# A change to a kernel

A Trainium2 kernel in Tile. Each change is traced through the code before it is run; then its result is given, and at the end why.

## The inputs

From the reference program:

~~~python
D_MODEL = 1024
BATCH = 1
SEQ = 1024
DEPTH = 1
GRID_W = 64
CTX_LEN = 256
FOURIER_WIDTH = D_MODEL // 2
FOURIER_GROUPS = 4
FOURIER_GROUP_DIM = FOURIER_WIDTH // FOURIER_GROUPS
LRU_WIDTH = D_MODEL
LRU_HEADS = 8
LRU_HEAD_DIM = LRU_WIDTH // LRU_HEADS
LRU_CONV_W = 4
LRU_C = 8.0
N_DIR = 2
D_FF = 2816
N_MOD = 6
RMS_EPS = 1e-6
IN_WIDTH = FOURIER_WIDTH + 2 * LRU_WIDTH + 2 * D_MODEL
kernel_name = "fourier_rglru_convffn_hybrid_dit"
_drawn_inputs = setup_inputs
def setup_inputs(seed: int = 0) -> dict:
    key = jax.random.key(seed)
    ks = jax.random.split(key, 24)
    f32 = jnp.float32
    L, D, R, F = DEPTH, D_MODEL, LRU_WIDTH, FOURIER_WIDTH
    def nrm(k, shape, scale):
        return jax.random.normal(k, shape, f32) * scale
    a_target = jax.random.uniform(ks[12], (L, N_DIR, R), f32, 0.9, 0.999)
    sig = a_target ** (1.0 / LRU_C)
    lru_lambda = jnp.log(sig) - jnp.log1p(-sig)
    return {
        "x": nrm(ks[0], (BATCH, SEQ, D), 1.0),
        "c": nrm(ks[1], (BATCH, D), 1.0),
        "ctx": nrm(ks[2], (BATCH, CTX_LEN, D), 1.0),
        "c_ctx": nrm(ks[3], (D,), 1.0),
        "mod_w": nrm(ks[4], (L, D, N_MOD * D), 0.5 * D ** -0.5),
        "mod_b": nrm(ks[5], (L, N_MOD * D), 0.02),
        "norm1_g": 1.0 + nrm(ks[6], (L, D), 0.02),
        "norm2_g": 1.0 + nrm(ks[7], (L, D), 0.02),
        "w_in": nrm(ks[8], (L, D, IN_WIDTH), D ** -0.5),
        "lru_conv_w": nrm(ks[9], (L, LRU_CONV_W, R), LRU_CONV_W ** -0.5),
        "lru_conv_b": nrm(ks[10], (L, R), 0.02),
        "lru_ga_w": nrm(ks[11], (L, N_DIR, LRU_HEADS, LRU_HEAD_DIM, LRU_HEAD_DIM), LRU_HEAD_DIM ** -0.5),
        "lru_ga_b": nrm(ks[13], (L, N_DIR, R), 0.02),
        "lru_gx_w": nrm(ks[14], (L, N_DIR, LRU_HEADS, LRU_HEAD_DIM, LRU_HEAD_DIM), LRU_HEAD_DIM ** -0.5),
        "lru_gx_b": nrm(ks[15], (L, N_DIR, R), 0.02),
        "lru_lambda": lru_lambda,
        "w_fourier": nrm(ks[16], (L, F, D), F ** -0.5),
        "w_lru_out": nrm(ks[17], (L, R, D), R ** -0.5),
        "w_o": nrm(ks[18], (L, D, D), D ** -0.5),
        "ffn_w_up": nrm(ks[19], (L, D, 2 * D_FF), D ** -0.5),
        "ffn_conv_w": nrm(ks[20], (L, 3, 3, 2 * D_FF), 1.0 / 3.0),
        "ffn_conv_b": nrm(ks[21], (L, 2 * D_FF), 0.02),
        "ffn_w_down": nrm(ks[22], (L, D_FF, D), D_FF ** -0.5),
        "final_g": 1.0 + nrm(ks[23], (D,), 0.02),
    }
def setup_inputs(seed=0):
    import zlib
    import numpy as np
    out = dict(_drawn_inputs(seed))
    spreads = {}
    factors = {'ctx': 2.944,
     'norm1_g': 6.526,
     'norm2_g': 8.0,
     'lru_ga_b': 8.0,
     'lru_gx_b': 8.0,
     'ffn_conv_b': 8.0,
     'final_g': 2.915}
    for name, (base, spread) in spreads.items():
        noise = np.random.default_rng([zlib.crc32(name.encode()), seed]).standard_normal(out[name].shape)
        drawn = base * np.exp(spread * noise) if base else spread * noise
        out[name] = __import__('jax').numpy.asarray(drawn.astype(out[name].dtype))
    for name, factor in factors.items():
        out[name] = (out[name] * factor).astype(out[name].dtype)
    return out
~~~

## The kernel

This version passes the check below. Parts that the changes do not touch are left out, as marked.

~~~python
import math
from collections import deque
import numpy as np
import concourse.bass as bass
from concourse import mybir
F32 = mybir.dt.float32
F32R = mybir.dt.float32r
AF = mybir.ActivationFunctionType
OP = mybir.AluOpType
S, D, C = 1024, 1024, 256
KT = D // 128
GH, GW = 16, 64
FF = 2816
NP = FF // 128
# ... lines 15 to 19 left out
class Slots:
    def __init__(self, tc, pool):
        self.tc, self.pool = tc, pool
        self.wide = tc.alloc_tile_pool(name="wide", bufs=1)
        self.f4 = deque(f"a{i}" for i in range(N4))
        self.f5 = deque(f"b{i}" for i in range(N5))
# ... lines 26 to 29 left out
    def narrow(self):
# ... lines 31 to 33 left out
        self.f5 = deque(f"c{i}" for i in range(N4B))
# ... lines 35 to 60 left out
class Weight:
    def __init__(self, k, load, shape, scale=None, hi="act", lo="dve"):
        self.k, self._load, self.shape, self.scale = k, load, shape, scale
# ... lines 64 to 68 left out
    def prep(self):
        if self.scale is not None:
            self.k.nc.gpsimd.tensor_tensor(self.raw, self.raw, self.scale(), op=OP.mult)
# ... lines 72 to 82 left out
class K:
    def __init__(self, tc, pools, a):
        self.tc, self.nc = tc, tc.nc
        self.cp, self.sp, self.gp, self.dp = pools
# ... lines 87 to 90 left out
        self.U = {}
        self.q = []
        self.nl = self.np = self.ns = self.nu = 0
        self.jobs = deque((q, k) for q in (3, 4, 2, 5) for k in range(KT))
        self.loaded, self.ended = deque(), deque()
    def copy(self, eng, out, in_):
        if eng == "act":
            self.nc.scalar.activation(out, in_, AF.Copy)
        elif eng == "dve":
# ... lines 100 to 108 left out
    def ahead(self, nl, ns, reserve=0):
        room = self.sl.room_all if self.any_ else self.sl.room
        q = self.q
        while True:
# ... lines 113 to 115 left out
            elif self.nl < len(q) and self.nl < self.nu + nl and \
# ... lines 117 to 152 left out
    def setup(self):
# ... lines 154 to 179 left out
        fcw = a["ffn_conv_w"][0].rearrange("i j (r p) -> (i j r) p", p=128)
        blocks += [[("fcw", fcw[i * 99:(i + 1) * 99], 99)] for i in range(4)]
# ... lines 182 to 184 left out
        for bi, b in enumerate(blocks):
# ... lines 186 to 192 left out
            elif bi == 2:
                self.rest = self.cp.tile([128, 512], F32, name="rest")
                at = n
                col = self.rest[:, 0:n]
            else:
                col = self.rest[:, at:at + n]
# ... lines 199 to 201 left out
            for name, ap, r in b:
                if name == "fcw":
                    self.par.setdefault("fcw", []).append(col)
# ... lines 205 to 215 left out
        ps = self.sm()
# ... lines 217 to 219 left out
    def par_rest(self):
        ps = self.sm()
# ... lines 222 to 226 left out
        self.copy("act", self.rest[:, 0:o], ps[:, 0:o])
    def fcw(self, tap, tile):
        r = tap * 44 + tile
        return self.par["fcw"][r // 99][:, r % 99:r % 99 + 1]
# ... lines 231 to 239 left out
    def softplus(self):
# ... lines 241 to 248 left out
        nc.scalar.activation(e, e, AF.Exp, scale=-1.0)
# ... lines 250 to 268 left out
    def mod(self, depth=3):
        nc, sl = self.nc, self.sl
        if self.loaded:
            q, k, t = self.loaded.popleft()
            col = self.s[:, k, 0:1]
            if k == 0:
                self.acc = t
                nc.vector.tensor_scalar(t, t, col, None, op0=OP.mult)
            else:
                nc.vector.scalar_tensor_tensor(self.acc, t, col, self.acc, op0=OP.mult, op1=OP.add)
                sl.free(t)
            if k == KT - 1:
                if q == 2:
                    self.g1row = self.mod_row(q)
                elif q == 5:
                    self.g2row = self.mod_row(q)
                self.ended.append([q, self.acc, 19])
# ... lines 286 to 290 left out
    def mod_finish(self):
# ... lines 292 to 295 left out
        q, acc, n = self.ended[0]
        wide = q in (2, 5)
        if n == 6 and wide:
            self.parts = [self.sl.get([128, 1024], F32R, any_=True) for _ in range(2)]
            self.copy("act", self.parts[0], acc)
            self.sub("dve", self.parts[1], acc, self.parts[0].bitcast(F32))
        if n in (0, -9):
            (self.mod_bcast if wide else self.mod_sums)(q, self.parts if wide else acc, int(n < 0))
        if n == -9:
            self.ended.popleft()
            self.sl.free(acc, *(self.parts if wide else ()))
# ... lines 307 to 313 left out
    def mod_mm(self, ts):
        ps = self.sm()
# ... lines 316 to 321 left out
        row = self.gp.tile([128, 512], F32, name="rowbuf", tag="rb")
# ... lines 323 to 341 left out
    def mod_bcast(self, q, acc, h):
        nc = self.nc
        row = self.g1row if q == 2 else self.g2row
        e = slice(h * 512, h * 512 + 512)
        ps = self.sm()
        for i, x in enumerate(acc):
            nc.tensor.matmul(ps, self.ones, x[:, e], start=not i, stop=bool(i))
        nc.vector.tensor_tensor(row[:, e], ps, row[:, e], op=OP.add)
    def mod_sums(self, q, acc, h):
# ... lines 351 to 354 left out
        ps = self.sm()
        for i in range(4):
            o = (4 * h + i) * 128
            nc.tensor.transpose(ps[:, i * 128:(i + 1) * 128], acc[:, o:o + 128], self.ident)
# ... lines 359 to 367 left out
    def rstd(self, ss):
# ... lines 369 to 374 left out
        nc.scalar.activation(t, ss, AF.Sqrt, bias=self.eps, scale=1.0 / D)
        def rest():
# ... lines 377 to 388 left out
        return rest
    def start(self):
# ... lines 391 to 412 left out
        def scaled(ts, t0, r=None):
            r = (r or self.rstd(ss[:, t0:t0 + len(ts)]))()
            for i, x in enumerate(ts):
                if i == 3:
                    nc.scalar.activation(x, x, AF.Copy, scale=r[:, i:i + 1])
# ... lines 418 to 451 left out
        def norm(k, al, be):
            hi, lo = sl.get([128, S], F32R), sl.get([128, S], F32R)
            f = sl.get([128, S], any_=True)
            nc.scalar.activation(hi, xT[k], AF.Identity, bias=be, scale=al)
# ... lines 456 to 542 left out
        ps = self.big()
# ... lines 544 to 556 left out
    def w_gate(self, j):
        nc, a = self.nc, self.a
        kk = self
        class G:
            small = True
            def load(s):
                s.raw = kk.gp.tile([128, 4, 128], F32, name="graw", tag="graw")
                nc.sync.dma_start(s.raw[:, 0:2, :], a["lru_ga_w"][0, :, j].rearrange("d p f -> p d f"))
                nc.sync.dma_start(s.raw[:, 2:4, :], a["lru_gx_w"][0, :, j].rearrange("d p f -> p d f"))
            def split(s):
                s.hi = kk.gp.tile([128, 4, 128], F32R, name="ghi", tag="ghi")
                s.lo = kk.gp.tile([128, 4, 128], F32R, name="glo", tag="glo")
# ... lines 569 to 575 left out
    def w_rows(self, ap, k, scale, lo="pool"):
        nc = self.nc
        w = Weight(self, lambda t: nc.sync.dma_start(t, ap[k * 128:(k + 1) * 128, :]), [128, 1024],
                   scale=scale, hi="act", lo=lo)
# ... lines 580 to 587 left out
        q.append(self.w_cols(win, GR, hi="act", lo="pool"))
        q.append(self.w_cols(win, LX, hi="dve", lo="pool"))
# ... lines 590 to 604 left out
    def proj(self, w, ps, chunks=(0, 1), ks=range(KT)):
# ... lines 606 to 626 left out
    def conv1(self, j, u, z, n):
# ... lines 628 to 630 left out
        nc.scalar.activation(u, z, AF.Identity, bias=self.par["cb"][:, j:j + 1], scale=tap[2])
# ... lines 632 to 640 left out
    def gates(self, j, U):
        nc, sl = self.nc, self.sl
        w = self.use(reserve=1)
        u, uh, ul = U
# ... lines 645 to 673 left out
        sl.free(*U)
        return out
    def decay(self, j, RI, U):
        nc, sl = self.nc, self.sl
        c = [slice(d * 8 + j, d * 8 + j + 1) for d in range(2)]
        ta = []
        for d in range(2):
            t = sl.get([128, C + S], big=True)
            nc.scalar.activation(t, RI[d][0], AF.Tanh, scale=self.c4[:, c[d]])
            ta.append(t)
        for d in range(2):
            nc.scalar.activation(RI[d][0], RI[d][0], AF.Exp, scale=self.cm8[:, c[d]])
        U = self.usplit(U) if U is not None else None
# ... lines 687 to 698 left out
        return ta, U
    def zy(self, j):
        w = self.use(reserve=1)
        ps = self.big()
# ... lines 703 to 706 left out
    def lru(self):
        nc, sl = self.nc, self.sl
        self.p = []
        u, ps = self.zx(0)
        self.conv1(0, u[:, C:], ps, S)
        U = self.usplit(u)
        for j in range(8):
# ... lines 714 to 719 left out
            RI = self.gates(j, U)
# ... lines 721 to 727 left out
            (hf, hb), U = self.decay(j, RI, u)
# ... lines 729 to 768 left out
    def fold(self, k):
# ... lines 770 to 775 left out
        e = self.gp.tile([128, H + 2], F32, name="fe", tag="ghi")
        o = self.gp.tile([128, H], F32, name="fo", tag="glo")
# ... lines 778 to 793 left out
        self.U[k] = hi, lo
        yield
    def fourier(self):
# ... lines 797 to 800 left out
        tc_ = self.gp.tile([128, 128], F32, name="tc_", tag="graw")
# ... lines 802 to 813 left out
        def w_load(k):
            wraw[k] = self.gp.tile([128, 4, 128], F32, name="wraw", tag="rb")
# ... lines 816 to 829 left out
        def project(k, U):
            hi, lo = U
# ... lines 832 to 834 left out
            for n in range(4):
                ev, od = bank[n][:, :, 0:66], bank[n][:, :, 64:128]
                e, o = slice(n * 128, n * 128 + 128), slice(H + n * 128, H + n * 128 + 128)
                calls += [(od, hi[:, o], oh, first, False), (od, hi[:, o], ol, False, False),
                          *([(ev[:, :, c], hi[:, e], eh[:, :, c], False, False) for c in (slice(0, 64), slice(64, 66))]
# ... lines 840 to 845 left out
            sl.free(*U)
        sf = []
        def gate(j, between=(), nl=3, ns=2, reserve=0):
# ... lines 849 to 861 left out
        self.U = {}
# ... lines 863 to 875 left out
        def evacuate():
            nonlocal vn, alt
            sl.free(*wk)
            vm.extend(self.gp.tile([2, 348], F32R, name="vm", tag=t) for t in ("ghi", "glo"))
            for x in vm:
                nc.gpsimd.memset(x[:, 252:].bitcast(F32), 0.0)
            alt = self.gp.tile([2, 258], F32R, name="alt", tag="rb")
# ... lines 883 to 919 left out
        for j in range(1, 5):
            k = 2 * j - 2
            project(k, self.U.pop(k))
            at = []
            if j < 4:
                at += [*((i, self.mod) for i in (4, 13, 22, 31, 40)),
                       (0, lambda: step(k + 2, k + 3)), (9, lambda: transform(k + 2)), (8, lambda: step(k + 2)),
                       (23, lambda: project(k + 1, self.U.pop(k + 1))), (24, lambda: step(k + 3)),
# ... lines 928 to 930 left out
            else:
                at += [(11, lambda: project(k + 1, self.U.pop(k + 1))), (11, evacuate), (1, lambda: self.mod(2)), (6, lambda: self.mod(2))]
            gate(j, at, *(((3, 2), (3, 2), (2, 2), (2, 1))[j - 1]))
        COLS = (0, 258), (258, 514), (514, 770), (770, 1026)
        def position(ps, i, m, lhs, mids=None):
            c = slice(*COLS[i])
# ... lines 937 to 939 left out
            for x in mids or ():
                nc.tensor.matmul(ps, x, alt, start=False, stop=x is mids[-1])
# ... lines 942 to 967 left out
        def single():
# ... lines 969 to 975 left out
            b = slice(32, 64)
# ... lines 977 to 991 left out
        def weights(c):
            b = slice(0, 126)
# ... lines 994 to 1005 left out
            for x in (r, e):
# ... lines 1007 to 1011 left out
                if x is r:
# ... lines 1013 to 1016 left out
        def weights_n():
# ... lines 1018 to 1021 left out
            b = slice(64, 96)
# ... lines 1023 to 1025 left out
        def release(k):
# ... lines 1027 to 1029 left out
            elif k == 2:
                weights_n()
            elif k in (3, 5):
# ... lines 1033 to 1036 left out
        def fmm(j, od, ea, eb):
            (eh, el), (oh, ol) = wf[j // 4]
            o = slice(j % 4 * 128, j % 4 * 128 + 128)
            p = slice(0, 126)
            A, B = slice(0, Q), slice(Q, H + 2)
# ... lines 1042 to 1046 left out
            n = slice(j * 128, j * 128 + 128)
# ... lines 1048 to 1052 left out
        def merge(j, ps, pb):
            od, ea, eb = ps[:, 0:H], ps[:, H:H + Q], pb
            f = sl.get([128, S], any_=True)
            e = self.gp.tile([128, H], F32, name="even", tag=("ghi", "glo")[j % 2])
# ... lines 1057 to 1064 left out
            def rest():
# ... lines 1066 to 1074 left out
            return rest
        rest = None
        self.ws = []
        self.ahead(3, 1)
        for j in range(8):
# ... lines 1080 to 1085 left out
            last, rest = rest, merge(j, ps, pb)
            if last is not None:
# ... lines 1088 to 1098 left out
        rest()
    def omm(self, t, ps, ks=range(KT)):
# ... lines 1101 to 1106 left out
    def out_proj(self):
# ... lines 1108 to 1112 left out
        self.x1 = [self.dp.tile([128, 1024], F32, name=f"x1_{t}") for t in range(8)]
# ... lines 1114 to 1123 left out
        def post(t, ps):
# ... lines 1125 to 1129 left out
            def rest():
                nc.vector.tensor_scalar(n, x[t], r(), None, op0=OP.mult)
                nc.sync.dma_start(self.x1[t], x[t])
                sl.free(x[t])
            return rest
# ... lines 1135 to 1138 left out
        def split(name, k, f, eng, hi=None):
            h, l = [self.B[name][i][k // 2][:, k % 2, :] for i in range(2)]
            if hi is None:
# ... lines 1142 to 1149 left out
        def turn0(k):
# ... lines 1151 to 1161 left out
            split("B21" if k > 3 else "B11", kp, f, "dve",
                  lambda h: nc.scalar.activation(h, ps, AF.Identity, bias=sh, scale=sc))
# ... lines 1164 to 1171 left out
        def scale1(kp, bank):
            st[kp] = sl.get([128, 2, 512], any_=True)
            for i, k in enumerate((kp, kp + 4)):
                nc.scalar.activation(st[kp][:, i], bank[:, i * 512:i * 512 + 512], AF.Identity,
                                     bias=self.sh2[:, k:k + 1], scale=self.a2[:, k:k + 1])
        def sums1(kp):
            f12, f22 = st[kp][:, 0], st[kp][:, 1]
            f11, f21 = f0[kp][:, 0], f0[kp][:, 1]
            t2 = self.gp.tile([128, 512], F32, name="t2", tag=("graw", "rb")[kp % 2])
# ... lines 1181 to 1201 left out
        rest = []
# ... lines 1203 to 1206 left out
        for t in range(8):
# ... lines 1208 to 1215 left out
            for i, f in enumerate(mm):
                f()
                if i == (5 if t < 3 else 17) and rest:
                    rest.pop()()
# ... lines 1220 to 1228 left out
            rest.append(post(t, ps))
            if t == 7:
                sl.free(self.g1row)
                rest.pop()()
# ... lines 1233 to 1241 left out
        banks = [self.U[n]["v"] for n in range(2)]
# ... lines 1243 to 1246 left out
        scale1(0, banks[0])
        scale1(1, banks[1])
        self.up_product(1, 0)
        low = sums1(0)
        turn1(2, banks[0])
        scale1(2, banks[0])
        for kp in range(1, 4):
            low2 = sums1(kp)
            low()
            low = low2
            if kp == 1:
                turn1(3, banks[1])
                scale1(3, banks[1])
                self.up_product(1, 2)
        low()
        for n in range(2):
            self.up_touch(n, "v0")
    PRODUCTS = (("A11", "B11", "a0"), ("S2", "T2", "a1"), ("A12", "B21", "a0"), ("S1", "T1", "v1"),
                ("S4", "B22", "a1"), ("S3", "T3", "v0"), ("A22", "T4", "v0"))
    def up_load(self, n):
        sl, w = self.sl, self.a["ffn_w_up_b"]
        u = self.U[n] = {"w": {}}
        for name, b in (("rg", n), ("rv", NP + n)):
            u[name] = sl.get([128, 1024], any_=True)
            self.nc.sync.dma_start(u[name], w[b])
    def up_sums(self, n, which=(0, 1, 2)):
        p, u = self.nc.gpsimd, self.U[n]
        L, R = slice(0, 512), slice(512, 1024)
        rg, rv = u["rg"], u["rv"]
        if 0 in which:
            u["x"] = self.sl.get([128, 1024], any_=True)
            p.tensor_tensor(u["x"][:, L], rg[:, L], rv[:, L], op=OP.subtract)
        if 1 in which:
            p.tensor_tensor(rv[:, L], rv[:, L], rv[:, R], op=OP.add)
        if 2 in which:
            p.tensor_tensor(u["x"][:, R], rv[:, R], u["x"][:, L], op=OP.subtract)
    def up_split(self, n, i):
        sl, u = self.sl, self.U[n]
        L, R = slice(0, 512), slice(512, 1024)
        name = self.PRODUCTS[i][0]
        t, e = {"A11": ("rg", L), "S1": ("rv", L), "S2": ("x", R), "A12": ("rg", R), "S3": ("x", L), "S4": ("rg", R),
                "A22": ("rv", R)}[name]
        src = u[t][:, e]
        w = u["w"][name] = sl.get([128, 2, 512], F32R, any_=True)
        self.copy("act", w[:, 0], src)
        self.sub("pool", w[:, 1], src, w[:, 0].bitcast(F32))
        if name == "A12":
            self.nc.gpsimd.tensor_tensor(src, src, u["x"][:, R], op=OP.subtract)
        if i == 5:
            sl.free(u["x"])
        if i == 4:
            sl.free(u["rg"])
        if i in (3, 6):
            u["both"] = u.get("both", 0) + 1
            if u["both"] == 2:
                sl.free(u["rv"])
    def up_banks(self, n):
        u = self.U[n]
        u["g"], u["v"] = [self.pp.tile([128, 1024], F32, name=x, tag="up", bufs=4) for x in ("ug", "uv")]
    def bank(self, n, b):
        t = self.U[n]["g" if b[0] == "a" else "v"]
        return t[:, 512:] if b[1] == "1" else t[:, 0:512]
    def up_touch(self, n, b):
        x = self.B["B11"][0][0][:, 0, :]
        self.nc.tensor.matmul(self.bank(n, b), x[:, 0:128], x, start=True, stop=True)
    def up_product(self, n, i):
        nc, u = self.nc, self.U[n]
        name, form, b = self.PRODUCTS[i]
        w, (bh, bl) = u["w"].pop(name), self.B[form]
        o = self.bank(n, b)
        fresh = i in (0, 3)
        for k in range(4):
            hi, lo = [w[:, j, k * 128:(k + 1) * 128] for j in range(2)]
            h, l = [x[k // 2][:, k % 2, :] for x in (bh, bl)]
            for m, (x, y) in enumerate(((hi, h), (hi, l), (lo, h))):
                first = fresh and k == 0 and m == 0
                nc.tensor.matmul(o, x, y, start=first, stop=k == 3 and m == 2, skip_group_check=not fresh)
        self.sl.free(w)
        if i == 0:
            self.copy("act", self.bank(n, "a1"), o)
# ... lines 1327 to 1350 stand in the diff
                    continue
# ... lines 1352 to 1365 stand in the diff
        self.sl.free(u["ga"])
        del self.U[n]
    def taps(self, n, x, count):
        t = self.U[n][x]
        for _ in range(min(count, len(t))):
            t.popleft()()
    def ffn(self):
        sl = self.sl
        self.G = [self.dp.tile([128, 1024], F32, name=f"G{n}") for n in range(NP)]
        last = NP - 1
        todo = deque([(0, 4), (0, 5), (0, 6), (1, 1), (1, 3), (1, 4), (1, 5), (1, 6)])
        self.down_plan()
        for n in range(NP):
            if n > 1:
                self.up_banks(n)
            if n + 2 < NP and n:
                self.up_load(n + 2)
            for m, i in [(n, 0), (n - 1, 6)] + [(n, i) for i in range(1, 6)]:
                if m >= 0 and not (n < 2 and i in (0, 2)):
                    if n == 0 or n == 1 and todo:
                        for _ in range(2 if n == 0 else 1):
                            if todo:
                                self.up_split(*todo.popleft())
                    self.up_product(m, i)
                    if m == last:
                        self.up_free(i)
                if n == 0:
                    if i == 3:
                        self.up_load(2)
                    if i == 4:
                        self.up_join(0, "g")
                        self.up_conv(0, "g")
                    continue
                if n + 1 < NP:
                    if n == 1 and i == 0:
                        self.up_sums(2)
                    self.up_split(n + 1, i)
                if n + 2 < NP and i in (3, 4, 5):
                    self.up_sums(n + 2, [i - 3])
                if i == 0:
                    self.taps(n - 1, "gt", 8)
                elif i == 6:
                    self.up_conv(n - 1, "v")
                elif i == 2 and n > 1:
                    self.glu(n - 2)
                elif i == 3:
                    self.taps(n - 1, "vt", 5)
                elif i == 4:
                    self.gelu(n - 1)
                    self.up_join(n, "g")
                    self.up_conv(n, "g")
                    self.taps(n - 1, "vt", 8)
            if n < last:
                self.up_join(n, "v")
        self.down()
    def up_free(self, i):
        for x in self.B[self.PRODUCTS[i][1]]:
            self.sl.free(*x)
        n = (2, 6, 4, 8, 8, 9, 9)[i]
        self.down_until(self.down_load, n)
        if i in (4, 5):
            for f in (self.down_hi, self.down_lo):
                self.down_until(f, i - 2)
    DOWN = (1, 2, 6, 7, 5, 4, 3)
    def down_plan(self):
        self.st, self.wd, self.ge, self.t2, self.ready, self.halves = {}, {}, {}, {}, {}, {}
        self.spare = None
        self.S2 = [self.dp.tile([128, 512], F32, name=f"S2_{i}") for i in range(11)]
        self.steps = [(p, i) for p in self.DOWN for i in range(11)]
        self.at = dict.fromkeys((self.down_load, self.down_sums, self.down_hi, self.down_lo), 0)
    def half(self):
        if self.spare is None:
            t = self.sl.get([128, 2, 512], any_=True)
            self.spare = t
            return t[:, 0], t
        t, self.spare = self.spare, None
        return t[:, 1], t
    def free_half(self, h):
        t = h[1]
        self.halves[id(t)] = self.halves.get(id(t), 0) + 1
        if self.halves[id(t)] == 2:
            del self.halves[id(t)]
            self.sl.free(t)
    def down_until(self, f, s):
        while self.at[f] < min(s, len(self.steps)):
            f(self.at[f], *self.steps[self.at[f]])
            self.at[f] += 1
    def down_weight(self, i, odd):
        w = self.wd[i, odd] = self.sl.get([128, 1024], any_=True)
        k = 2 * i + odd
        self.nc.sync.dma_start(w, self.a["ffn_w_down"][0][k * 128:(k + 1) * 128, :])
    def down_load(self, s, p, i):
        q = self.nc.sync
        L, R = slice(0, 512), slice(512, 1024)
        if p == 1:
            if (i, 0) not in self.wd:
                self.down_weight(i, 0)
            self.ge[i] = self.sl.get([128, 1024], any_=True)
            q.dma_start(self.ge[i], self.G[2 * i])
        elif p == 2:
            self.down_weight(i, 1)
        if p in (2, 6, 5, 4):
            self.st[s] = self.half()
            q.dma_start(self.st[s][0], self.G[2 * i + 1][:, L if p == 2 else R])
        elif p == 3:
            t = self.st[s] = self.sl.get([128, 1024], any_=True)
            q.dma_start(t[:, L], self.G[2 * i + 1][:, L])
            q.dma_start(t[:, R], self.S2[i])
    def down_sums(self, s, p, i):
        v = self.nc.vector
        L, R = slice(0, 512), slice(512, 1024)
        e, o, g = self.wd.get((i, 0)), self.wd.get((i, 1)), self.ge.get(i)
        if p == 2:
            v.tensor_tensor(g[:, L], g[:, L], g[:, R], op=OP.subtract)
            v.tensor_tensor(e[:, L], e[:, R], e[:, L], op=OP.subtract)
        elif p == 6:
            x = self.st[s][0]
            v.tensor_tensor(x, x, g[:, L], op=OP.subtract)
            self.nc.sync.dma_start(self.S2[i], x)
            t = self.t2[i] = self.half()
            v.tensor_tensor(t[0], o[:, R], e[:, L], op=OP.subtract)
            v.tensor_tensor(o[:, L], o[:, L], t[0], op=OP.subtract)
        elif p == 7:
            v.tensor_tensor(e[:, R], o[:, R], e[:, R], op=OP.subtract)
        elif p == 5:
            h = self.st.pop(s)
            v.tensor_tensor(g[:, R], g[:, R], h[0], op=OP.add)
            self.free_half(h)
        elif p == 3:
            x = self.st[s]
            v.tensor_tensor(x[:, L], x[:, L], x[:, R], op=OP.subtract)
    def factors(self, s, p, i):
        L, R = slice(0, 512), slice(512, 1024)
# ... lines 1499 to 1517 left out
    def down(self):
        nc, sl, a = self.nc, self.sl, self.a
        v, g = nc.vector, nc.gpsimd
        last = NP - 1
        H = slice(0, 512), slice(512, 1024)
# ... lines 1523 to 1525 left out
        tags = ("ghi", "graw", "glo", "rb")
        tasks = deque()
        c11 = [None] * 4
        u = w = p5 = fg = None
        def temp(j):
            return self.gp.tile([128, 512], F32, name="r", tag=tags[j])
        def fetch(t):
            y[t] = sl.get([128, 1024], any_=True)
            nc.sync.dma_start(y[t], self.x1[t])
# ... lines 1535 to 1556 left out
        for p in self.DOWN:
# ... lines 1558 to 1560 left out
            for i in range(11):
                if p == 1:
# ... lines 1563 to 1567 left out
                    if i == 2:
                        self.glu(last - 1)
                    if i < 9:
                        self.taps(last, "gt" if i < 4 else "vt", 2 if i < 8 else 8)
                    if i == 5:
                        self.gelu(last)
                    if i == 9:
                        self.glu(last)
# ... lines 1576 to 1607 left out
            elif p == 6:
# ... lines 1609 to 1614 left out
            elif p == 7:
# ... lines 1616 to 1623 left out
            elif p == 5:
# ... lines 1625 to 1643 left out
            elif p == 4:
# ... lines 1645 to 1670 left out
def build(tc, a):
    with tc.tile_pool(name="const", bufs=1) as cp, tc.tile_pool(name="slots", bufs=1) as sp, \
            tc.tile_pool(name="gate", bufs=1) as gp, \
            tc.tile_pool(name="scratch", bufs=1, space=bass.MemoryType.DRAM) as dp, tc.manual_schedule():
        k = K(tc, (cp, sp, gp, dp), a)
# ... lines 1676 to 1729 left out
~~~

## The check

Each version is built for the chip and then run in the instruction-level simulator with its race detector on. The run must end, and the outputs must be finite and agree with the reference within bounds. A version can fail by a data race, a semaphore race, a deadlock, NaN or inf, wrong values, a read of memory that it has not written, or a refusal by the build. The simulator fills memory that was never written with NaN and refuses most reads of bytes that still belong to an earlier tile. Tile gives a tile its slot at its first write; tiles of one tag take their slots in the order in which the code first writes them, while other ready work may be reordered; a deadlock over slots is found when the kernel is built.

## Change 1, to the kernel above

~~~diff
--- before.py
+++ after.py
@@ -1327,24 +1327,24 @@
         elif i == 1:
             self.copy("act", self.bank(n, "v0"), o)
         elif i == 3:
-            u["p5"] = self.gp.tile([128, 512], F32, name="p5", tag=("ghi", "graw")[n % 2])
+            u["p5"] = self.gp.tile([128, 512], F32, name="p5", tag="ghi")
             self.copy("act", u["p5"], o)
         elif i == 5:
-            u["u3"] = self.gp.tile([128, 512], F32, name="u3", tag=("glo", "rb")[n % 2])
+            u["u3"] = self.gp.tile([128, 512], F32, name="u3", tag="glo")
             self.copy("act", u["u3"], o)
     def up_join(self, n, x):
         o, p = (self.bank(n, "a1"), self.U[n]["p5"]) if x == "g" else (self.bank(n, "v1"), self.U[n]["u3"])
         self.nc.vector.tensor_tensor(o, o, p, op=OP.add)
     def up_conv(self, n, x):
         u = self.U[n]
-        u[x + "a"], u[x + "t"] = self.conv(u[x], n if x == "g" else NP + n)
-    def conv(self, ps, ti):
+        u[x + "a"], u[x + "t"], u[x + "r"] = self.conv(u[x], n if x == "g" else NP + n, x == "v" and n < NP - 1)
+    def conv(self, ps, ti, shared=False):
         nc = self.nc
         acc = self.sl.get([128, S], any_=True)
         nc.scalar.activation(acc, ps, AF.Identity, bias=self.par["fcb"][:, ti:ti + 1], scale=self.fcw(4, ti))
         a3 = acc.rearrange("p (y x) -> p y x", y=GH)
         p3 = ps.rearrange("p (y x) -> p y x", y=GH)
-        taps = deque()
+        taps, rest = deque(), None
         for dy in (-1, 0, 1):
             for dx in (-1, 0, 1):
                 if dy == 0 and dx == 0:
@@ -1352,14 +1352,26 @@
                 y0, y1, x0, x1 = max(0, -dy), GH - max(0, dy), max(0, -dx), GW - max(0, dx)
                 o = a3[:, y0:y1, x0:x1]
                 i = p3[:, y0 + dy:y1 + dy, x0 + dx:x1 + dx]
+                if shared and rest is None:
+                    rest = []
+                    h = (y1 - y0 + 1) // 2
+                    for tag, e in (("graw", slice(0, h)), ("rb", slice(h, y1 - y0))):
+                        m = self.gp.tile([128, 512], F32, name="m", tag=tag)
+                        m = m[:, 0:(min(e.stop, y1 - y0) - e.start) * (x1 - x0)].rearrange("p (y x) -> p y x", x=x1 - x0)
+                        nc.scalar.activation(m, i[:, e], AF.Copy, scale=self.fcw((dy + 1) * 3 + dx + 1, ti))
+                        rest.append((o[:, e], m))
+                    continue
                 taps.append(lambda o=o, i=i, w=self.fcw((dy + 1) * 3 + dx + 1, ti):
                             nc.vector.scalar_tensor_tensor(o, i, w, o, op0=OP.mult, op1=OP.add))
-        return acc, taps
+        return acc, taps, rest
     def gelu(self, n):
         g = self.U[n]["ga"]
         self.nc.scalar.activation(g, g, AF.Gelu_apprx_tanh)
     def glu(self, n):
         nc, u = self.nc, self.U[n]
+        if u["vr"] is not None:
+            for o, m in u["vr"]:
+                nc.gpsimd.tensor_tensor(o, o, m, op=OP.add)
         nc.gpsimd.tensor_tensor(u["ga"], u["ga"], u["va"], op=OP.mult)
         self.sl.free(u["va"])
         nc.sync.dma_start(self.G[n], u["ga"])
~~~

### Trace

1. The diff, in order.
- `up_product`: `p5` now always takes tag `ghi` and `u3` always `glo`. Before, each alternated with `graw` and `rb` by the parity of n.
- `up_conv`: a third result goes into `u[x + "r"]`. `shared` is true for x == "v" and n < 21.
- `conv`: in the shared case the first off-centre tap is not queued for DVE. Two [128, 512] F32 tiles `m`, tags `graw` and `rb`, are written by ScalarE from the `uv` PSUM tile, and (output slice, m) pairs are stored in `rest`.
- `glu`: for each stored pair, GpSimd adds m into `va` before the ga*va product.

2. Shapes of the new tap. The first loop trip is dy = -1, dx = -1: y0 = 1, y1 = 16, x0 = 1, x1 = 64, so `o` and `i` are [128, 15, 63]. h = 16 // 2 = 8. The first half has 8*63 = 504 columns and the second 7*63 = 441, both within 512. `slice(8, 15)` gives 7 rows, matching the min expression. Each tile is fully written over the view that is later read, so no unwritten bytes arise.

3. Weight index. The deferred tap uses `self.fcw((dy + 1) * 3 + dx + 1, ti)` = tap 0, as the queued lambda would. ScalarE computes Copy(scale * in) with a [128, 1] scale, and acc later receives it by addition. Arithmetic is the same sum in another order. Seven taps stay in the deque, and `taps` bounds its count with `min(count, len(t))`, so 5 then 8 drains all seven.

4. Engine legality. The new ScalarE instruction reads PSUM and writes SBUF, both allowed. The GpSimd add has `o` (a slice of acc, SBUF) and `m` (SBUF), with no PSUM operand; the Trainium skill's PSUM page forbids GpSimd only PSUM operands. `u["vr"]` exists before every `glu`, because `up_conv(n, "v")` assigns it, with None when not shared. For the last tile n = 21, `shared` is false.

5. Does dropping the alternation of `p5` hurt? `p5(n)` is written after product (n, 3), and read by `up_join(n, "g")` at i == 4 of the same trip. The next `ghi` write is `p5(n+1)`, one trip later. The reader precedes the next writer in the code. `u3(n)` is written at i == 5 and read by `up_join(n, "v")` at the end of the trip, again ahead of `u3(n+1)`. One slot each suffices.

6. Is `graw`/`rb` free when m comes first? The first shared conv is `up_conv(0, "v")` in trip n = 1 at i == 6. The last printed earlier user is `t2`, tag `("graw", "rb")[kp % 2]`, in `sums1`, which is called before `ffn`; `p5` and `u3` no longer use these tags.

7. How long does m(n) live, against the next m? The trip's order is `[(n, 0), (n - 1, 6)] + [(n, i) for i in range(1, 6)]`, so i runs 0, 6, 1, 2, 3, 4, 5.
- Trip 1: i = 6 writes m(0) in `graw` and `rb`. i = 2 does no `glu`, because of `n > 1`. m(0) remains unread by GpSimd.
- Trip 2: i = 6 runs `up_conv(1, "v")`, whose ScalarE Copy is the first write of m(1) on `graw`. Only later, at i = 2, does `self.glu(n - 2)` = glu(0) read m(0).
The pool is `name="gate", bufs=1`, so each tag has one slot. m(1) needs the slot that m(0) holds until glu(0) has finished.

8. Could glu(0) run ahead of the m(1) write? Its data are ready by then: `gelu(0)` and the `vt` taps of 0 are in trip 1. The question is what sits between them on the two queues. Between i = 6 and glu(0), trip 2 issues:
- i = 1: `up_product(2, 1)` with a ScalarE copy, then `up_split(3, 1)`: `self.copy("act", w[:, 0], src)` on ScalarE and `self.sub("pool", w[:, 1], src, w[:, 0]...)` on GpSimd.
- i = 2: `up_split(3, 2)`, the same pair plus the GpSimd `subtract` for A12.
- then `glu(0)` on GpSimd.
ScalarE and GpSimd queues are strict FIFO by the Trainium skill's PSUM page. In code order the ScalarE queue holds m(1), then the S2 copy; the GpSimd queue holds the S2 sub, then glu(0). m(1) waits for glu(0); glu(0) stands behind the sub; the sub waits for the copy; the copy stands behind m(1). That closes a cycle.

9. Is the code order really the queue order? `build` enters `tc.manual_schedule()`, and the trip is interleaved by hand, which points to emission in code order. A scheduler free to hoist the S2 copy and glu(0) above m(1) would escape. Nothing printed shows such a hoist, so this is the remaining doubt. The release of m(0) depends on all its accessors, glu(0) included, so the slot cannot be handed over early and become silent corruption.

10. Middle and last trips. At n = 10, i = 6 writes m(9) while m(8) awaits glu(8) at i = 2: the same inversion. At n = 21, m(20) is written before glu(19). In `down`, glu(20) runs at i == 2 of p == 1, and the last conv adds no m. Whether `temp(j)` touches `graw` before that stands in omitted lines and is not needed here.

11. Ordering of `va`. The DVE taps of `va` precede glu in the code, and GpSimd updates the same tile afterwards. Tile orders the cross-engine dependency. The two halves name disjoint rows, 0–7 and 8–14 of `o`. The product then reads `va` partly across adds by GpSimd, each core on its own partitions, since operands share partitions. No value fault appears.

12. Weighing. Shapes, weights, engines and the p5/u3 tags hold. The one fault is the lifetime of m: the single slot of `graw` is requested for m(1) before m(0)'s last reader is issued, with the S2 copy and sub closing the loop between ScalarE and GpSimd. It is met in trip 2, and the forecast is a deadlock over slots, likely reported at build.

Verdict before the run: it deadlocks (chance of passing: 14 in 100).

### Result

The version deadlocked.

~~~text
DeadlockException: Deadlock detected!
Tile m_6080 (needed by I-6081, InstActivation from kernel.py::1361) is waiting for a slot of tag 'graw' of pool 'gate' (bufs=1); all of that tag's slots are held by m_5944.
If the tiles on a line above must be live at the same time, raise bufs= for their tag or give some of them another tag.
  line 1738, in kernel: with _tile.TileContext(nc) as tc:
~~~

## Trying a fix

Steps 7 and 8 found this fault: `m_6080`, activation I-6081, wants the one `graw` slot held by `m_5944`, whose GpSimd reader stands in a later `glu`. The repair must issue both adds before the next trip's `up_conv(n - 1, "v")`; the end of `i == 4` follows all queued taps.

~~~diff
--- before.py
+++ after.py
@@ -1370,7 +1370,4 @@
     def glu(self, n):
         nc, u = self.nc, self.U[n]
-        if u["vr"] is not None:
-            for o, m in u["vr"]:
-                nc.gpsimd.tensor_tensor(o, o, m, op=OP.add)
         nc.gpsimd.tensor_tensor(u["ga"], u["ga"], u["va"], op=OP.mult)
         self.sl.free(u["va"])
@@ -1428,4 +1425,6 @@
                     self.up_conv(n, "g")
                     self.taps(n - 1, "vt", 8)
+                    for o, m in self.U[n - 1]["vr"]:
+                        self.nc.gpsimd.tensor_tensor(o, o, m, op=OP.add)
             if n < last:
                 self.up_join(n, "v")
~~~

Each m is now written at i = 6 and read at i = 4 of the same trip, so one slot per tag suffices. The branch runs for tiles 0 to 20, all with a list in `vr`; tile 21 has none and never reaches it. The adds wait only for work issued earlier, so no queue cycle appears. What remains is `u3` of tile 21, now in `glo` instead of `rb`, against temporaries in the omitted lines of `down`; a clash there is possible but unlikely. Chance of passing: 87 in 100.

The patched version passed the check.

The run confirms the `graw` and `rb` lifetimes for tiles 0 to 20, though the patched version was not run on a chip. The patch cures the fault and keeps the change's tags, the ScalarE tiles `m` and the GpSimd adds; it moves only the place of the adds. The try's "must" is too strict: the message also offers a higher `bufs=` or another tag. It gives up some slack: the adds, and GpSimd work behind them from i = 5 on, now wait for that tile's last DVE taps. The forecast's "possible but unlikely" about `glo` in `down` was a guess at left-out lines; no clash showed.

## Why change 1 failed

The deciding rule comes from the code and the message: a tag with `bufs=1` passes its slot on only after all uses of the tile in it, so the last reader must not itself wait, by data or by queue order, for the tag's next first write.

Before the change the first off-centre tap was a DVE instruction that read `uv` directly. No temporary had to live until `glu`.

On a chip. The build stops while the instructions are being ordered, so no program exists and nothing reaches a chip.

The trace in hindsight. The forecast was right, and by the real cause. Step 7 decided it, with step 8 giving the cycle between the queues.

Step 5 is false in one place: u3(n) "read by `up_join(n, "v")` at the end of the trip". The code guards that call with `if n < last`, so it holds for n = 0 to 20. For n = 21 the join is not in the printed lines.

These counts hold: 15 rows by 63, 504 and 441 columns, seven queued taps, glu(19) after m(20).

Step 9 left open whether a hoist could escape; it rested on a guess from `tc.manual_schedule()`. The result settles that no such escape happened. Step 10 left `temp(j)` to omitted lines. The patched version reads m(20) before `down` begins, so its run does not settle whether `temp(j)` would clash with an m(20) held until glu(20).

To carry over. When a software-pipelined loop gains a temporary in a one-slot tag, check that its last reader can finish without waiting for anything that stands behind the next first write of that tag. Issuing the reader before that write, after only earlier work, is enough. A later reader is in danger when the queues lead back to that write, as from `glu(n - 2)` to `up_conv(n - 1, "v")`, which comes before it in the same trip.
